# A change to a kernel

A Trainium2 kernel in raw Bass. Each change is traced through the code before it is run; then its result is given, and at the end why.

## The inputs

From the reference program:

~~~python
D_MODEL = 2048
BATCH = 1
SEQ = 256
DEPTH = 1
CHUNK = 64
PLE_DIM = 256
EPS = 1e-6
ATT_HEAD_DIM = 64
ATT_WIDTH = D_MODEL // 2
ATT_HEADS = ATT_WIDTH // ATT_HEAD_DIM
BAND_CHUNKS = 9
MAX_REL_DIST = 256
GLA_HEADS = 4
GLA_WIDTH = D_MODEL // 2
GLA_DV = GLA_WIDTH // GLA_HEADS
GLA_KEY_WIDTH = GLA_WIDTH // 2
GLA_DK = GLA_KEY_WIDTH // GLA_HEADS
GLA_GATE_RANK = 16
GLA_GATE_TAU = 16.0
MIX_WIDTH = ATT_WIDTH + GLA_WIDTH
IN_SPLITS = (ATT_WIDTH, ATT_WIDTH, ATT_WIDTH,
             GLA_KEY_WIDTH, GLA_KEY_WIDTH,
             GLA_WIDTH, GLA_WIDTH,
             GLA_GATE_RANK)
IN_PROJ_WIDTH = sum(IN_SPLITS)
D_FF = 5632
CONV_WIDTH = 3
HEAD_DIM = 64
A_Q_HEADS = 16
A_KV_HEADS = 4
A_GROUP = A_Q_HEADS // A_KV_HEADS
WINDOW = 128
B_HEADS = 16
BLOCK = 128
D_FF_2 = ((8 * D_MODEL // 3 + 255) // 256) * 256
A_Q_W = A_Q_HEADS * HEAD_DIM
A_KV_W = A_KV_HEADS * HEAD_DIM
B_W = B_HEADS * HEAD_DIM
IN_WIDTH = sum(IN_SPLITS_2)
_drawn_inputs = setup_inputs
def setup_inputs(seed=0):
    out = dict(first_inputs(seed))
    for name, value in second_inputs(seed + 1).items():
        if name != "x":
            out[name + "_2"] = value
    return out
def setup_inputs(seed=0):
    import zlib
    import numpy as np
    out = dict(_drawn_inputs(seed))
    spreads = {}
    factors = {'b_ffn_conv': 3.537,
     'norm_ple_w': 6.219,
     'norm_mix_g_2': 5.25,
     'sink_logits_2': 34.841,
     'norm_ffn_g_2': 4.071,
     'norm_final_g_2': 7.633}
    for name, (base, spread) in spreads.items():
        noise = np.random.default_rng([zlib.crc32(name.encode()), seed]).standard_normal(out[name].shape)
        drawn = base * np.exp(spread * noise) if base else spread * noise
        out[name] = __import__('jax').numpy.asarray(drawn.astype(out[name].dtype))
    for name, factor in factors.items():
        out[name] = (out[name] * factor).astype(out[name].dtype)
    return out
~~~

## The kernel

This version passes the check below. Parts that the changes do not touch are left out, as marked.

~~~python
from contextlib import ExitStack
import concourse.bass as bass
from concourse import mybir
F32 = mybir.dt.float32
F32R = mybir.dt.float32r
ACT = mybir.ActivationFunctionType
ALU = mybir.AluOpType
AXX = mybir.AxisListType.X
P = 128
T = 256
TB = T // P
D = 2048
KT = D // P
NT = 512
EPS = 1e-6
RING = 4
CHUNK_KT = 2
HD = 64
# ... lines 19 to 24 left out
GLA_DV = 256
GLA_KW = GLA_HEADS * GLA_DK
GLA_W = GLA_HEADS * GLA_DV
RANK = 16
TAU = 16.0
LOOK = 64
# ... lines 31 to 36 left out
FF = 5632
FKT = FF // P
# ... lines 39 to 54 left out
C_DOWN2 = C_UP2 + 2 * FF // NT * 8
C_END = C_DOWN2 + D // NT * FKT // 2
# ... lines 57 to 66 left out
A_DOWN2 = (A_UP2[0] + 11, A_UP2[1] + 11)
# ... lines 68 to 76 left out
N_IN1, N_F1, N_PLE, N_END1, N_IN2, N_F2, N_END2 = range(7)
QG_COL, KG_COL, VG_COL = 0, GLA_KW, 2 * GLA_KW
# ... lines 79 to 106 left out
def pair(v, p):
    return v[p] if isinstance(v, tuple) else v
def two_blocks_kernel(nc, x, p, norm_mix_w, w_in, rel_bias, w_gate_up, b_gate, gla_norm_w, w_out, norm_ffn_w,
# ... lines 110 to 112 left out
    with ctx:
        def sem(name):
            return ctx.enter_context(nc.semaphore(name))
        place = [nc.sbuf_base + (-nc.sbuf_base) % 64]
        def sb(name, shape, dt=F32, at=None):
            size = 4
            for n in shape[1:]:
                size *= n
            size += -size % 64
            if at is None:
                at = place[0]
                place[0] += size
            else:
                ends.append(at + size)
# ... lines 127 to 133 stand in the diff
        place[0] += -place[0] % 2048
        X = sb("X", [P, TB, D])
        stationary = place[0]
        AH = sb("AH", [P, KT, T], F32R)
        AL = sb("AL", [P, KT, T], F32R)
        WR = sb("WR", [P, RING, CHUNK_KT, NT])
        WH = sb("WH", [P, RING, CHUNK_KT, NT], F32R)
        WL = sb("WL", [P, RING, CHUNK_KT, NT], F32R)
        junk = sb("junk", [P, NT])
# ... lines 143 to 149 left out
        inv = sb("inv", [P, 7, TB])
        base = place[0] + (-place[0]) % 512
# ... lines 152 to 159 left out
        LA = sb("LA", [P, TB, GLA_KW], at=late_b)
# ... lines 161 to 172 left out
        QD = sb("QD", [P, GLA_HEADS, T], at=o2 + 8192)
        KI = sb("KI", [P, GLA_HEADS, T], at=o2 + 12288)
        ST = sb("ST", [P, 3, GLA_HEADS, GLA_DV], at=o2 + 16384)
        WGH = sb("WGH", [P, KT * RANK + P - RANK], F32R, at=o2 + 28672)
        WGL = sb("WGL", [P, KT * RANK + P - RANK], F32R, at=o2 + 30208)
# ... lines 178 to 193 left out
        BH = sb("BH", [P, FKT, T], F32R, at=base)
        BL = sb("BL", [P, FKT, T], F32R, at=base + FKT * T * 4)
# ... lines 196 to 203 left out
        fw2 = sb("fw2", [P, D], at=o3)
# ... lines 205 to 235 left out
        acc = ctx.enter_context(nc.psum_tensor("acc", [P, 2, TB, NT], F32))
        tp = ctx.enter_context(nc.psum_tensor("tp", [P, 4, NT], F32))
        def acc_bank(n):
            return acc[:, n // 2, n % 2, :]
        w_loaded = [sem(f"w_loaded{s}") for s in range(RING)]
        hi_done, lo_done, chunk_used = sem("hi_done"), sem("lo_done"), sem("chunk_used")
        acc_free = [sem("acc_free0"), sem("acc_free1")]
        turned, turned_hi, turned_lo = sem("turned"), sem("turned_hi"), sem("turned_lo")
        x_in = [sem(f"x_in{n}") for n in range(KT // CHUNK_KT)]
        x_scaled, squared, sums, mean, root, inv_ready = (
            sem("x_scaled"), sem("squared"), sem("sums"), sem("mean"), sem("root"), sem("inv_ready"))
        norm_first, norms_in, convs_in, masks, mask_step = sem("norm_first"), sem("norms_in"), sem("convs_in"), sem("masks"), sem("mask_step")
        bias_in, bias_masked = sem("bias_in"), sem("bias_masked")
        qk_turned, qk_copied, qk_copied_v = sem("qk_turned"), sem("qk_copied"), sem("qk_copied_v")
        s_full, s_read, s_max, s_neg, e_done, pt_full, pt_copied = (
            sem("s_full"), sem("s_read"), sem("s_max"), sem("s_neg"), sem("e_done"), sem("pt_full"),
            sem("pt_copied"))
        p_scaled = sem("p_scaled")
        rec_done = sem("rec_done")
        gate_in, gate_pad, gate_hi, gate_lo, gate_pe, gate_v = (
            sem("gate_in"), sem("gate_pad"), sem("gate_hi"), sem("gate_lo"), sem("gate_pe"), sem("gate_v"))
        gla_in, logit_full, logit_step, softplus, la_done = (
            sem("gla_in"), sem("logit_full"), sem("logit_step"), sem("softplus"), sem("la_done"))
        end_full, cum_full, end_exp, cum_exp, ke_done = (
            sem("end_full"), sem("cum_full"), sem("end_exp"), sem("cum_exp"), sem("ke_done"))
        g_turned, qk_decayed, upd_full, state_done = (
            sem("g_turned"), sem("qk_decayed"), sem("upd_full"), sem("state_done"))
        at_full, at_zero, at_copied, at_masked = sem("at_full"), sem("at_zero"), sem("at_copied"), sem("at_masked")
        og_full, og_squared, og_mean, og_root, og_inv, og_read, og_read_a, yg_done = (
            sem("og_full"), sem("og_squared"), sem("og_mean"), sem("og_root"), sem("og_inv"), sem("og_read"),
            sem("og_read_a"), sem("yg_done"))
        p_in, vec_turned, vec_ready = sem("p_in"), sem("vec_turned"), sem("vec_ready")
        u_turned, c_init, tap1, conv_done, gelu_done, h_ready, h_hi, h_lo = (
            sem("u_turned"), sem("c_init"), sem("tap1"), sem("conv_done"), sem("gelu_done"),
            sem("h_ready"), sem("h_hi"), sem("h_lo"))
        hb_turned, hb_hi, hb_lo, g_mul = sem("hb_turned"), sem("hb_hi"), sem("hb_lo"), sem("g_mul")
        fw_in, sk_in, kd_done, sink_set = sem("fw_in"), sem("sk_in"), sem("kd_done"), sem("sink_set")
        o_full, o_hi, o_lo = sem("o_full"), sem("o_hi"), sem("o_lo")
        z_full, m_done, z_read, ez_done, ln_done, sp_done, arg_full, a_done, stick_pv = (
            sem("z_full"), sem("m_done"), sem("z_read"), sem("ez_done"), sem("ln_done"), sem("sp_done"),
            sem("arg_full"), sem("a_done"), sem("stick_pv"))
        def slices_of(count):
            return lambda n: (acc_free[n % 2], pair(count, n % 2) + n // 2 + 1)
        def slices_scaled(first):
            return lambda n: (x_scaled, first + n + 1)
        masks_r = sem("masks_r")
        m_ready = sem("m_ready")
        weighted, scaled_act, scaled_dve = sem("weighted"), sem("scaled_act"), sem("scaled_dve")
# ... lines 284 to 290 stand in the diff
        def wide(v, shape):
            return v.to_broadcast(shape)
        def rows(w, kt, cols):
            return w[kt * P:(kt + CHUNK_KT) * P, cols].rearrange("(a p) n -> p a n", p=P)
        def by_row(v):
            return v.rearrange("(k p) -> k p", p=P)
        @block.sync
        def _(sp):
            def load(w, kt, cols, base, j, it=None, per=0):
                n = base + j
                first = it is None and n < RING
                at = n if it is None else n + per * it
                if not first:
                    sp.wait_ge(hi_done, at - RING + 1)
                    sp.wait_ge(lo_done, at - RING + 1)
                sp.dma_start(WR[:, n % RING], rows(w, kt, cols)).then_inc(w_loaded[n % RING], 16)
            def tile(w, col, nk, base, j0, it=None, per=0, kt0=0):
                for q in range(nk // CHUNK_KT):
                    load(w, kt0 + CHUNK_KT * q, bass.ds(col, NT), base, j0 + q, it, per)
            def plain(w, base, n0, n1):
                with sp.Fori(n0, n1) as n:
                    tile(w, n * NT, KT, base, 0, n, 8)
            sp.dma_start(norm_rows[0:KT, :], by_row(norm_mix_w)).then_inc(norm_first, 16)
            for n in range(KT // CHUNK_KT):
                cols = slice(n * T, (n + 1) * T)
                sp.dma_start(X[:, :, cols], x[:, cols].rearrange("(a p) n -> p a n", p=P)).then_inc(x_in[n], 16)
                load(w_in, CHUNK_KT * n, slice(QG1, QG1 + NT), C_IN1, n)
            def queries_and_keys(n, i):
                for q in range(KT // CHUNK_KT):
                    j = C_IN1 + 8 * n + q
                    sp.wait_ge(hi_done, j - RING + 1)
                    sp.wait_ge(lo_done, j - RING + 1)
                    for t, col in enumerate((QA1, KA1)):
                        cols = slice(col + i * (NT // 2), col + (i + 1) * (NT // 2))
                        sp.dma_start(WR[:, j % RING, :, t * (NT // 2):(t + 1) * (NT // 2)],
                                     rows(w_in, CHUNK_KT * q, cols)).then_inc(w_loaded[j % RING], 16)
# ... lines 327 to 334 left out
            with sp.Fori(0, FF // NT) as n:
                tile(w_up, n * NT, KT, C_UP1, 0, n, 16)
                tile(w_up, n * NT + FF, KT, C_UP1, 8, n, 16)
            with sp.Fori(0, D // NT // 2) as n:
                for half in range(2):
                    tile(w_down, n * (2 * NT) + half * NT, FKT, C_DOWN1, half * FKT // 2, n, FKT)
# ... lines 341 to 343 left out
            plain(w_in2, C_IN2, 0, 8704 // NT)
            with sp.Fori(0, D // NT) as n:
                tile(w_bra, n * NT, KT // 2, C_BR, 0, n, 8)
                tile(w_brb, n * NT, KT // 2, C_BR, 4, n, 8)
            plain(w_out2, C_OUT2, 0, D // NT)
            with sp.Fori(0, FF // NT) as n:
                tile(w_up2, n * NT, KT, C_UP2, 0, n, 16)
                tile(w_up2, n * NT + FF, KT, C_UP2, 8, n, 16)
# ... lines 352 to 362 stand in the diff
            pool.wait_ge(mask_step, 1)
            pool.affine_select(out=ident[:], in_=ident[:], compare_op=ALU.not_equal, fill=1.0, base=0,
                               pattern=[[-1, P]], channel_multiplier=1).then_inc(masks, 1)
            for n, w in enumerate((norm_ffn_w, norm_ple_w, norm_mix_g2, norm_ffn_g2, final_w)):
                pool.dma_start(norm_rows[(n + 1) * KT:(n + 2) * KT, :], by_row(w)).then_inc(norms_in, 16)
            pool.dma_start(norm_rows[6 * KT:, :], by_row(gla_norm_w)).then_inc(norms_in, 16)
            for tap in range(3):
                pool.dma_start(conv_rows[:, tap], by_row(w_conv[tap])).then_inc(convs_in, 16)
# ... lines 371 to 388 left out
            pool.wait_ge(chunk_used, 3)
# ... lines 390 to 392 left out
            pool.wait_ge(chunk_used, 20)
# ... lines 394 to 404 left out
            pool.wait_ge(chunk_used, C_PROJ)
# ... lines 406 to 414 left out
                               pattern=[[1, 2 * P]], channel_multiplier=-1).then_inc(kd_done, 1)
            pool.wait_ge(acc_free[0], A_IN2 + 2)
            for tb in range(TB):
                for twin in range(2):
                    pool.tensor_copy(KD[:, tb, :, twin, :], PQ[:, tb, KA2:KA2 + KV_HEADS * HD]
                                     .rearrange("p (g d) -> p g d", d=HD)).then_inc(kd_done, 1)
            pool.wait_ge(hb_lo, 2 * (FF // NT))
# ... lines 422 to 446 stand in the diff
                for g in gs:
                    n = group + g
                    if every:
                        pe.wait_ge(*ready(g))
                    elif ready is not None and g % 2 == 0:
                        pe.wait_ge(*ready(g // 2))
                    if n >= 4:
                        pe.wait_ge(turned_lo, n - 3)
                    for k in range(2):
                        for tb in range(TB):
                            mm = pe.transpose(tp[:, n % 4, k * T + tb * P:k * T + (tb + 1) * P],
                                              src(2 * g + k, tb), ident[:])
                    mm.then_inc(turned, 1)
            def x_cols(kt, tb):
                return X[:, tb, kt * P:(kt + 1) * P]
            def turn_ahead(src, group, ready, q0):
                def go(q):
                    if q0 <= q < q0 + 4:
                        turn(src, group, [q - q0], ready)
                return go
            def turned_tile(src, group, H, L, nk, base, a, count, ready=None, ahead=False, also=None):
                if not ahead:
                    turn(src, group, range(4), ready)
                def rest(q):
                    if also is not None:
                        also(q)
                    if q < 4 and nk == KT:
                        turn(src, group, [4 + q], ready)
# ... lines 475 to 484 stand in the diff
                    tile(H, L, KT, base, 8 * n, n % 2, pair(count, n % 2) + n // 2,
                         between=after if n == D // NT - 1 else None)
            def half(h):
                return slice((h % 2) * HD, (h % 2 + 1) * HD)
            def scores(p, g, Q, K, k_at):
                for a, b, c in ((0, P, P), (P, T, T)):
                    for h in (2 * p, 2 * p + 1):
                        o = tp[:, banks(p)[h % 2], a:a + c]
                        mm = pe.matmul(o, Q[half(h), p, a:b], K[half(h), k_at(h), 0:c], start=True, stop=True)
                        if a:
                            mm.then_inc(s_full, 1)
            def turn_weights(p, g, B, extra=0):
                pe.wait_ge(p_scaled, 2 * g + 2)
                for h in range(2):
                    for b in range(3):
                        col = b * P + (extra if b else 0)
                        mm = pe.transpose(tp[:, banks(p)[h], b * P:(b + 1) * P], B[:, h, col:col + P], ident[:])
                    mm.then_inc(pt_full, 1)
            def weigh(p, B, v_of):
                o = tp[:, banks(p)[0], :]
                for kb in range(TB):
                    for h in range(2):
                        mm = pe.matmul(o[half(h), kb * P:T], v_of(2 * p + h, kb), B[:, h, kb * T:kb * T + T - kb * P],
                                       start=(kb == 0), stop=(kb == 1), skip_group_check=True)
                mm.then_inc(o_full, 1)
# ... lines 510 to 512 left out
            def turn_convs(q):
# ... lines 514 to 520 left out
                for n in range(4):
                    mm = pe.transpose(acc_bank(2)[:, n * 2 * FKT:(n + 1) * 2 * FKT], conv_rows[:, n, :],
                                      ident[0:2 * FKT, 0:2 * FKT])
                mm.then_inc(vec_turned, 1)
# ... lines 525 to 532 left out
            def turn_four(m, block_of, bank):
                for b in range(4):
                    mm = pe.transpose(tp[:, bank, b * P:(b + 1) * P], block_of(b // TB, b % TB), ident[:])
                mm.then_inc(qk_turned, 1)
# ... lines 537 to 541 left out
            def gate_logits():
                pe.wait_ge(gate_lo, 1)
                for k in range(KT):
                    cols = slice(k * RANK, k * RANK + P)
                    pe.matmul(tp[:, 0, 0:T], WGH[:, cols], AH[:, k], start=(k == 0), stop=False)
                    pe.matmul(tp[:, 0, 0:T], WGH[:, cols], AL[:, k], start=False, stop=False)
                    mm = pe.matmul(tp[:, 0, 0:T], WGL[:, cols], AH[:, k], start=False, stop=(k == KT - 1))
                mm.then_inc(gate_pe, 1)
            def gla_slot(s):
                if s == GATE_SLOT:
                    gate_logits()
                elif s == UP_SLOT:
                    pe.wait_ge(gate_v, 1)
                    pe.wait_ge(gla_in, 32)
                    for tb in range(TB):
                        mm = pe.matmul(tp[:, 2 + tb, :], glT[:, tb * P:(tb + 1) * P], wgu[:], start=True, stop=True)
                    mm.then_inc(logit_full, 1)
                elif s == DECAY_SLOT:
                    pe.wait_ge(masks, 6)
                    pe.wait_ge(la_done, 1)
                    for tb in range(TB):
                        mm = pe.matmul(tp[:, tb, :], tri_gt[:], LA[:, tb, :], start=True, stop=True)
                    mm.then_inc(end_full, 1)
                elif s == DECAY_SLOT + 1:
                    for tb in range(TB):
                        for h in range(GLA_HEADS):
                            mm = pe.matmul(tp[:, 2 + h // 2, (h % 2) * T + tb * P:(h % 2) * T + (tb + 1) * P],
                                           LA[:, tb, h * P:(h + 1) * P], tri_le[:], start=True, stop=True)
                    mm.then_inc(cum_full, 1)
                elif GTURN_SLOT <= s < GTURN_SLOT + GLA_HEADS:
# ... lines 572 to 576 left out
                    for m, col in enumerate((QG_COL, KG_COL)):
                        for tb in range(TB):
                            mm = pe.transpose(tp[:, h, m * T + tb * P:m * T + (tb + 1) * P],
                                              P1[:, tb, col + h * P:col + (h + 1) * P], ident[:])
                    mm.then_inc(g_turned, 1)
                elif s in (STATE_SLOT, STATE_SLOT + 1):
# ... lines 583 to 586 left out
                    for h in range(2 * (s - STATE_SLOT), 2 * (s - STATE_SLOT) + 2):
                        for c in range(2):
                            rows_c = slice(c * LOOK, (c + 1) * LOOK)
                            mm = pe.matmul(tp[:, 2 * c + h // 2, (h % 2) * GLA_DV:(h % 2 + 1) * GLA_DV],
# ... lines 591 to 593 left out
                    mm.then_inc(upd_full, 1)
                elif s == STATE_SLOT + 3:
                    pe.wait_ge(state_done, GLA_HEADS)
                    for h in range(GLA_HEADS):
                        mm = pe.matmul(tp[:, h // 2, (h % 2) * GLA_DV:(h % 2 + 1) * GLA_DV],
# ... lines 599 to 602 left out
                elif s == ATTN_SLOT:
                    pe.wait_ge(state_done, 2 * GLA_HEADS)
                    for tb in range(TB):
                        for h in range(GLA_HEADS):
                            cols = slice(tb * P, (tb + 1) * P)
                            mm = pe.matmul(tp[:, 2 + tb, h * P:(h + 1) * P], KI[:, h, cols], QD[:, h, cols],
                                           start=True, stop=True)
                    mm.then_inc(at_full, 1)
                elif OUT_SLOT <= s < OUT_SLOT + 4:
# ... lines 612 to 615 left out
                    for h in range(2 * hs, 2 * hs + 2):
# ... lines 617 to 620 left out
                        for half_ in range(2):
# ... lines 622 to 624 left out
                            mm = pe.matmul(o[half_ * LOOK:(half_ + 1) * LOOK, :],
# ... lines 626 to 658 left out
            for n in range(1, GATE1 // NT):
                tile(AH, AL, KT, C_IN1 + 8 * n, 0, n % 2, A_IN1 + n // 2,
                     between=lambda q: in1_slot(8 * n + q))
# ... lines 662 to 664 left out
            def turn_u(a, it, first):
                def go(q):
# ... lines 667 to 671 left out
                    for fb in range(4):
                        for tb in range(TB):
                            mm = pe.transpose(tp[:, 2 * a + fb // 2, (fb % 2) * T + tb * P:(fb % 2) * T + (tb + 1) * P],
# ... lines 675 to 695 left out
            for n in range(D // NT):
                tile(BH, BL, FKT, C_DOWN1, n * FKT // 2, n % 2, A_DOWN1 + n // 2,
                     between={0: last_u, D // NT - 1: turn_p}.get(n))
# ... lines 699 to 780 left out
            for n in range(W_TILE, S_TILE):
                tile(XH, XL, KT, C_IN2, 8 * n, n % 2, A_IN2 + n // 2,
                     between=lambda q: window_slot(8 * (n - W_TILE) + q))
            for n in range(S_TILE, IN2_TILES):
                tile(XH, XL, KT, C_IN2, 8 * n, n % 2, A_IN2 + n // 2,
                     between=lambda q: stick_slot(8 * (n - S_TILE) + q))
# ... lines 787 to 798 left out
            tile(AH, AL, KT // 2, C_BR + 8 * n, 4, 1, A_BR[1] + n, kt0=KT // 2,
                 between=turn_ahead(m_cols, G_M2, slices_merged, 0))
            four_tiles(m_cols, G_M2, MH, ML, C_OUT2, A_OUT2, slices_merged, ahead=True,
                       after=turn_ahead(x_cols, G_F2, slices_of(A_OUT2), 2))
            def turn_h(it, first):
                def go(q):
# ... lines 805 to 807 left out
                    if not first:
                        pe.wait_ge(hb_lo, 2 * it)
                    for fb in range(4):
                        for tb in range(TB):
                            mm = pe.transpose(tp[:, fb // 2, (fb % 2) * T + tb * P:(fb % 2) * T + (tb + 1) * P],
                                              HB[:, tb, fb * P:(fb + 1) * P], ident[:])
                        if fb % 2:
                            mm.then_inc(hb_turned, 1)
# ... lines 816 to 818 left out
            tile(AH, AL, KT, C_UP2, 16, 0, A_UP2[0] + 1, between=turn_h(0, True))
            tile(AH, AL, KT, C_UP2, 24, 1, A_UP2[1] + 1)
            with pe.Fori(2, FF // NT) as i:
                tile(AH, AL, KT, C_UP2, 0, 0, A_UP2[0], i, 16, between=turn_h(i - 1, False))
                tile(AH, AL, KT, C_UP2, 8, 1, A_UP2[1], i, 16)
            def last_h(q):
                turn_h(FF // NT - 1, False)(q)
                if q == (FKT - 4) // CHUNK_KT - 1:
                    pe.wait_ge(hb_lo, 2 * (FF // NT))
# ... lines 828 to 834 stand in the diff
                for j in js:
                    n = base + j
                    if n >= C_END:
                        continue
                    at = n if it is None else n + per * it
                    act.wait_ge(w_loaded[n % RING], 16 * landed(n) if it is None
                                else 16 * landed(n) + 16 * (per // RING) * it)
                    if it is not None or n >= RING:
                        act.wait_ge(chunk_used, at - RING + 1)
                    act.activation(WH[:, n % RING], WR[:, n % RING], ACT.Copy).then_inc(hi_done, 1)
            def turn(H, group, gs, w=None):
                for g in gs:
                    n = group + g
                    act.wait_ge(turned, n + 1)
                    if w is None:
                        last = act.activation(H[:, 2 * g:2 * g + 2, :].rearrange("p a t -> p (a t)"), tp[:, n % 4, :],
                                              ACT.Copy)
                    else:
                        for k in range(2):
                            last = act.activation(H[:, 2 * g + k, :], tp[:, n % 4, k * T:(k + 1) * T], ACT.Copy,
                                                  scale=gain(w, 2 * g + k))
                    last.then_inc(turned_hi, 1)
# ... lines 857 to 862 stand in the diff
                        k = 8 * norm + 2 * n + tb
                        if k:
                            act.wait_ge(squared, k)
                        act.activation(junk[:], X[:, tb, n * NT:(n + 1) * NT], ACT.Square,
                                       accum_out=ss[:, tb, n:n + 1]).then_inc(squared, 1)
            def sqrt_of(norm):
                act.wait_ge(mean, norm + 1)
                act.activation(sroot[:], smean[:], ACT.Sqrt).then_inc(root, 1)
            def hi_and_turn(base, j0, H, group, gs, w=None):
                for g in gs:
                    hi(base, [j0 + g - gs[0]])
                    turn(H, group, [g], w)
            def start(base, H, group, w, ready, norm, done=0):
                for n in range(4):
                    hi_and_turn(base, 4 + n, H, group, [4 + n], w)
                    if n >= done:
                        squares(ready, norm, [n])
                if done:
                    hi(base, [8])
                sqrt_of(norm)
            def plain(base, n_it, per=16):
# ... lines 884 to 896 left out
            def exps(n, h, S, B, M, R, extra=0):
# ... lines 898 to 901 left out
                act.activation(B[:, n % 2, 0:mid], S[:, n % 2, 0:mid], ACT.Exp, bias=M[:, h, 0:1],
                               accum_out=R[:, h, 0:1])
                act.activation(B[:, n % 2, mid:3 * P + 2 * extra], S[:, n % 2, mid:3 * P + 2 * extra], ACT.Exp,
                               bias=M[:, h, 1:2], accum_out=R[:, h, 1:2]).then_inc(e_done, 1)
            def copy_weights(p, g, B):
                for h in range(2):
# ... lines 908 to 910 left out
                    act.activation(B[:, h, :], tp[:, banks(p)[h], 0:3 * P], ACT.Copy).then_inc(pt_copied, 1)
            def out_hi(H, kt, p, g):
                act.wait_ge(o_full, g + 1)
                act.activation(H[:, kt, :], tp[:, banks(p)[0], 0:T], ACT.Copy).then_inc(o_hi, 1)
            def copy_pair(Q, K, m, p, bank):
                if m % 2 == 0:
                    act.wait_ge(qk_turned, m + 1)
                    act.activation(Q[:, p, :], tp[:, bank, 0:T], ACT.Copy, scale=HD ** -0.5)
                    act.activation(K[:, p, :], tp[:, bank, T:2 * T], ACT.Copy).then_inc(qk_copied, 1)
            def gla_slot(s):
                if s == GATE_SLOT - 3:
                    act.wait_ge(masks, 6)
                    act.activation(ident_r[:], ident[:], ACT.Copy)
                    act.activation(mask_r[:], neg_mask[:], ACT.Copy).then_inc(masks_r, 1)
                elif s == GATE_SLOT - 2:
                    act.wait_ge(gate_in, 16)
                    act.wait_ge(gate_pad, 1)
                    act.activation(WGH[:, 0:KT * RANK], WG[:].rearrange("p k n -> p (k n)"), ACT.Copy).then_inc(gate_hi, 1)
# ... lines 929 to 959 left out
                elif OUT_SLOT <= s < OUT_SLOT + 4:
                    tb, hs = divmod(s - OUT_SLOT, 2)
                    act.wait_ge(og_full, s - OUT_SLOT + 1)
                    for h in range(2 * hs, 2 * hs + 2):
# ... lines 964 to 966 left out
                        act.activation(junk[:, 0:GLA_DV], tp[:, 2 * tb + hs, (h % 2) * GLA_DV:(h % 2 + 1) * GLA_DV],
                                       ACT.Square, accum_out=osq[:, tb, h:h + 1]).then_inc(og_squared, 1)
# ... lines 969 to 971 left out
                elif s in (ROOT_SLOT, ROOT_SLOT + 1):
                    hs = s - ROOT_SLOT
                    act.wait_ge(og_inv, 1)
                    for h in range(2 * hs, 2 * hs + 2):
                        last = act.activation(P1[:, 1, VG_COL + h * GLA_DV:VG_COL + (h + 1) * GLA_DV],
                                              tp[:, 2 + hs, (h % 2) * GLA_DV:(h % 2 + 1) * GLA_DV], ACT.Copy,
                                              scale=oiv[:, 1, h:h + 1])
# ... lines 979 to 1082 left out
            def copy_window(q):
                m = PAIRS + q
                if q in (0, 2):
                    act.wait_ge(qk_turned, m + 1)
                    act.activation(QT2[:, 2 * q:2 * q + 2, :].rearrange("p a t -> p (a t)"), tp[:, q, :], ACT.Copy,
                                   scale=HD ** -0.5).then_inc(qk_copied, 1)
                elif q == 4:
                    act.wait_ge(qk_turned, m + 1)
                    act.activation(KT2[:, 0:2, :].rearrange("p a t -> p (a t)"), tp[:, q - 4, :],
                                   ACT.Copy).then_inc(qk_copied, 1)
# ... lines 1093 to 1111 left out
            def gates(n):
                a = (S_TILE + n) % 2
                act.wait_ge(chunk_used, C_IN2 + 8 * (S_TILE + n + 1))
                if n == 4:
                    act.wait_ge(o_full, 2 * PAIRS)
                for tb in range(TB):
                    last = act.activation(PG[:, tb, n * NT:(n + 1) * NT], acc[:, a, tb, :], ACT.Sigmoid,
                                          scale=inv[:, N_IN2, tb:tb + 1])
# ... lines 1120 to 1153 left out
            def up2(it, split):
                split(range(8, 12))
                act.wait_ge(inv_ready, N_F2 + 1)
                act.wait_ge(chunk_used, C_UP2 + 8 + 16 * it)
                for tb in range(TB):
                    s = act.activation(SG[:, tb, :], acc[:, 0, tb, :], ACT.Silu, scale=inv[:, N_F2, tb:tb + 1])
# ... lines 1160 to 1162 left out
                for b in range(2):
                    act.wait_ge(hb_turned, 2 * it + b + 1)
                    act.activation(BH[:, bass.ds(it * 4 + 2 * b, 2), :].rearrange("p a t -> p (a t)"), tp[:, b, :],
                                   ACT.Copy).then_inc(hb_hi, 1)
                split(range(22, 24))
            with act.Fori(0, FF // NT) as i:
                up2(i, lambda js: hi(C_UP2, js, i, 16))
            act.preload_act_table_set("sqrt_and_others")
            hi(C_DOWN2, range(8, 4 + FKT // 2))
            for n in range(1, D // NT):
                hi(C_DOWN2 + n * (FKT // 2), range(4, 8))
                squares(slices_of(A_DOWN2), N_END2, [n - 1])
                hi(C_DOWN2 + n * (FKT // 2), range(8, 4 + FKT // 2))
# ... lines 1176 to 1189 stand in the diff
                for j in js:
                    n = base + j
                    if n >= C_END:
                        continue
                    at = n if it is None else n + per * it
                    dve.wait_ge(hi_done, at + 1)
                    dve.tensor_tensor(WL[:, n % RING], WR[:, n % RING], WH[:, n % RING].bitcast(F32),
                                      ALU.subtract).then_inc(lo_done, 1)
            def turn(H, L, group, gs, w=None):
                for g in gs:
                    n = group + g
                    dve.wait_ge(turned_hi, n + 1)
                    if w is None:
                        last = dve.tensor_tensor(L[:, 2 * g:2 * g + 2, :].rearrange("p a t -> p (a t)"), tp[:, n % 4, :],
                                                 H[:, 2 * g:2 * g + 2, :].bitcast(F32).rearrange("p a t -> p (a t)"),
                                                 ALU.subtract)
                    else:
                        for k in range(2):
                            last = dve.scalar_tensor_tensor(
                                L[:, 2 * g + k, :], tp[:, n % 4, k * T:(k + 1) * T], gain(w, 2 * g + k),
# ... lines 1210 to 1216 stand in the diff
                dve.wait_ge(root, n + 1)
                dve.reciprocal(inv[:, n, :], sroot[:]).then_inc(inv_ready, 1)
                dve.wait_ge(inv_ready, n + 1)
            def scaled(dst, a, base, it, n):
                dve.wait_ge(chunk_used, base + 8 * (a + 1) + 16 * it)
                for tb in range(TB):
                    last = dve.tensor_scalar(dst(tb), acc[:, a, tb, :], inv[:, n, tb:tb + 1], None, ALU.mult)
                last.then_inc(acc_free[a], 1)
            def residual(n, a, end, it=0, per=0):
                dve.wait_ge(chunk_used, end + per * it)
                for tb in range(TB):
                    xs = X[:, tb, bass.ds(n * NT, NT)]
                    last = dve.tensor_tensor(xs, acc[:, a, tb, :], xs, ALU.add)
                last.then_inc(acc_free[a], 1)
            def lo_and_turn(base, j0, H, L, group, gs, w=None):
                for g in gs:
                    lo(base, [j0 + g - gs[0]])
                    turn(H, L, group, [g], w)
            def residuals(base, per, last, first=4):
                for n in range(D // NT):
                    if n < D // NT - 1:
                        lo(base + n * per, range(4 if n else first, 4 + per))
                    else:
# ... lines 1240 to 1245 stand in the diff
            dve.tensor_copy(vec[:, 0:KT], acc_bank(3)[:, 0:KT]).then_inc(vec_ready, 1)
            for n in range(8):
                turn(AH, AL, G_X1, [n], 0)
                lo(C_IN1, [n])
            norm(N_IN1)
            lo(C_IN1, range(8, 10))
            dve.wait_ge(vec_turned, 2)
            dve.tensor_copy(gnw[:], acc_bank(3)[:, 6 * KT:6 * KT + GLA_DV // P]).then_inc(gnw_in, 1)
            dve.tensor_copy(vec[:, KT:6 * KT], acc_bank(3)[:, KT:6 * KT]).then_inc(vec_ready, 1)
            dve.tensor_copy(vec[:, 6 * KT:], acc_bank(2)[:, 0:8 * FKT]).then_inc(acc_free[1], 1)
            dve.wait_ge(vec_ready, 2)
            dve.tensor_tensor(nw[:, 3, :], nw[:, 3, :], nw[:, 5, :], ALU.mult).then_inc(vec_ready, 1)
# ... lines 1258 to 1260 left out
            def copy_pair(Q, K, m, p, bank):
                if m % 2:
                    dve.wait_ge(qk_turned, m + 1)
                    dve.tensor_scalar(Q[:, p, :], tp[:, bank, 0:T], HD ** -0.5, None, ALU.mult)
                    dve.tensor_copy(K[:, p, :], tp[:, bank, T:2 * T]).then_inc(qk_copied_v, 1)
            def normalise(n, h, B, R, C, extra=0):
# ... lines 1267 to 1271 left out
                dve.tensor_scalar(B[:, n % 2, mid:mid + T], B[:, n % 2, mid:mid + T], C[:, h, 1:2], None,
                                  ALU.mult).then_inc(p_scaled, 1)
# ... lines 1274 to 1277 left out
            def state(c, h, bank):
# ... lines 1279 to 1282 left out
                else:
                    dve.scalar_tensor_tensor(ST[:, c, h, :], ST[:, c - 1, h, :], EB[:, h, (c + 1) * LOOK - 1:(c + 1) * LOOK],
                                             upd, ALU.mult, ALU.add).then_inc(state_done, 1)
            def gla_slot(s):
# ... lines 1287 to 1293 left out
                elif s == UP_SLOT:
                    dve.wait_ge(gla_in, 32)
                    dve.wait_ge(logit_full, 1)
                    for tb in range(TB):
                        dve.scalar_tensor_tensor(LG[:, tb, :], tp[:, 2 + tb, :], inv[:, N_IN1, tb:tb + 1], bgb[:],
                                                 ALU.mult, ALU.add).then_inc(logit_step, 1)
# ... lines 1300 to 1310 left out
                elif s == DECAY_SLOT + 2:
                    dve.wait_ge(end_exp, 1)
                    dve.tensor_tensor(KE[:], KE[:], P1[:, :, KG_COL:KG_COL + GLA_KW], ALU.mult).then_inc(ke_done, 1)
                elif GTURN_SLOT <= s < GTURN_SLOT + GLA_HEADS:
# ... lines 1315 to 1317 left out
                    dve.scalar_tensor_tensor(QD[:, h, :], tp[:, h, 0:T], GLA_DK ** -0.5, EB[:, h, :], ALU.mult,
                                             ALU.mult).then_inc(qk_decayed, 1)
                    dve.tensor_tensor(KI[:, h, :], tp[:, h, T:2 * T], EN[:, h, :], ALU.mult).then_inc(qk_decayed, 1)
# ... lines 1321 to 1332 left out
                elif s == OUT_SLOT + 3:
                    dve.wait_ge(og_squared, 2 * GLA_HEADS)
                    dve.tensor_scalar(osm[:], osq[:], 1.0 / GLA_DV, EPS, ALU.mult, ALU.add).then_inc(og_mean, 1)
# ... lines 1336 to 1346 left out
            def maxima(h):
# ... lines 1348 to 1360 left out
                dve.tensor_scalar(nmax[:, h, :], rmax[:, h, :], -1.0, None, ALU.mult).then_inc(s_neg, 1)
            def yg(n):
                i = n - R_TILES[0]
                cols = slice(VG_COL + i * NT, VG_COL + (i + 1) * NT)
# ... lines 1365 to 1458 left out
            def gated(n):
                dve.wait_ge(acc_free[n % 2], A_PLE + n // 2 + 1)
                cols = slice(n * NT, (n + 1) * NT)
# ... lines 1462 to 1475 left out
            for n in range(D // NT):
                lo(C_IN2, [9 + n])
                cols = slice(n * NT, (n + 1) * NT)
# ... lines 1479 to 1497 left out
            def window_maxima(h):
# ... lines 1499 to 1512 left out
                dve.tensor_scalar(nmax2[:, h, :], rmax2[:, h, :], -1.0, None, ALU.mult).then_inc(s_neg, 1)
            def copy_window(q):
                m = PAIRS + q
                if q in (1, 3):
                    dve.wait_ge(qk_turned, m + 1)
                    dve.tensor_scalar(QT2[:, 2 * q:2 * q + 2, :].rearrange("p a t -> p (a t)"), tp[:, q, :],
                                      HD ** -0.5, None, ALU.mult).then_inc(qk_copied_v, 1)
# ... lines 1520 to 1547 left out
            def softplus_argument(h):
# ... lines 1549 to 1553 left out
                dve.scalar_tensor_tensor(SE[:, i, :], SM[:, i, :], -2.0, z, ALU.mult, ALU.add).then_inc(z_read, 1)
# ... lines 1555 to 1572 left out
            def merge(n, second, first=None):
                ga, gb = PG[:, :, bass.ds(n * NT, NT)], PG[:, :, bass.ds(n * NT + D, NT)]
                dve.wait_ge(chunk_used, 8 * n + (C_BR + 4))
                dve.tensor_tensor(ga, acc[:, 0] if first is None else first, ga, ALU.mult).then_inc(acc_free[0], 1)
                second()
                dve.wait_ge(chunk_used, 8 * n + (C_BR + 8))
                dve.tensor_tensor(gb, acc[:, 1], gb, ALU.mult).then_inc(acc_free[1], 1)
# ... lines 1580 to 1592 left out
            def up2(it, split):
                split(range(8, 20))
                dve.wait_ge(chunk_used, C_UP2 + 16 + 16 * it)
# ... lines 1596 to 1601 left out
                for b in range(2):
                    dve.wait_ge(hb_hi, 2 * it + b + 1)
                    cols = bass.ds(it * 4 + 2 * b, 2)
                    dve.tensor_tensor(BL[:, cols, :].rearrange("p a t -> p (a t)"), tp[:, b, :],
                                      BH[:, cols, :].bitcast(F32).rearrange("p a t -> p (a t)"),
                                      ALU.subtract).then_inc(hb_lo, 1)
                split(range(22, 24))
            with dve.Fori(0, FF // NT) as i:
                up2(i, lambda js: lo(C_UP2, js, i, 16))
            for n in range(D // NT):
                if n == 0:
                    lo(C_DOWN2, range(8, 4 + FKT // 2))
                else:
                    lo(C_DOWN2 + n * (FKT // 2), range(4, 12))
                    if n == 1:
                        dve.wait_ge(fg_in, 16)
                    dve.wait_ge(squared, 8 * N_END2 + 2 * n)
                    xs = X[:, :, (n - 1) * NT:n * NT]
                    dve.tensor_tensor(xs, xs, wide(fw2[:, None, (n - 1) * NT:n * NT], [P, TB, NT]),
                                      ALU.mult).then_inc(weighted, 1)
# ... lines 1622 to 1644 stand in the diff
          'w_out_2', 'norm_ffn_g_2', 'w_ffn_in_2', 'w_ffn_down_2', 'norm_final_g_2']
def kernel(**inputs):
    import numpy as _np
    import concourse.bacc as _bacc
    from concourse import mybir as _mybir
    from concourse.bass_utils import run_bass_kernel_spmd as _run
    nc = _bacc.Bacc("TRN2", target_bir_lowering=False, num_devices=1)
    arrays, args = {}, []
# ... lines 1653 to 1662 left out
~~~

## The check

Each version is built for the chip and then run in the instruction-level simulator with its race detector on. The run must end, and the outputs must be finite and agree with the reference within bounds. A version can fail by a data race, a semaphore race, a deadlock, NaN or inf, wrong values, a read of memory that it has not written, or a refusal by the build. The simulator fills memory that was never written with NaN and refuses most reads of bytes that still belong to an earlier tile. The race detector takes semaphore waits and drains, with what follows from them, as order. Queue order serves between TensorE's matmuls and transposes, except in the row-tile case below; on another engine it does not order a compute instruction's write after an earlier compute instruction's read, whatever the distance. It also counts as data races, when nothing orders them, two engines on one PSUM bank and 32-partition quadrant, reads included; two matmuls from different row tiles of one tiling mode into one bank and quadrant; and two Pool instructions in which different Q7 cores both read or both write the same 16 partitions, the cores being counted from each operand's start partition. A wait on an engine's compute instruction covers its earlier compute instructions. Most reads of SBUF or PSUM bytes last written under another tensor's name are refused, padding included.

## Change 1, to the kernel above

~~~diff
--- before.py
+++ after.py
@@ -127,7 +127,7 @@
             return nc.alloc_sbuf_tensor_at(name, shape, dt, offset=at)
         ends = []
         vec = sb("vec", [P, 6 * KT + 4 * 2 * FKT])
-        ss = sb("ss", [P, TB, 4])
+        ss = sb("ss", [P, TB, 5])
         ssum = sb("ssum", [P, TB])
         nw = vec[:, 0:6 * KT].rearrange("p (n k) -> p n k", k=KT)
         cw = vec[:, 6 * KT:].rearrange("p (n k) -> p n k", k=2 * FKT)
@@ -284,7 +284,8 @@
         inv_both, gnw_in = sem("inv_both"), sem("gnw_in")
         def evacuated(n):
             return acc_free[n % 2], A_IN1 + n // 2 + 1
-        fg_in, out_done, last_added = sem("fg_in"), sem("out_done"), sem("last_added")
+        fg_in, out_done, last_added, early_rows, sums_clear = (
+            sem("fg_in"), sem("out_done"), sem("last_added"), sem("early_rows"), sem("sums_clear"))
         block = ctx.enter_context(nc.Block())
         def gain(w, kt):
             return gnw[:, kt % 2:kt % 2 + 1] if w is gnw else nw[:, w, kt:kt + 1]
@@ -352,11 +353,12 @@
             with sp.Fori(0, D // NT // 2) as n:
                 for half in range(2):
                     tile(w_down2, n * (2 * NT) + half * NT, FKT, C_DOWN2, half * FKT // 2, n, FKT)
-            for n, ready, count in ((0, scaled_act, 1), (3, scaled_dve, 1), (1, scaled_act, 2), (2, scaled_dve, 2)):
-                sp.wait_ge(ready, count)
-                sp.dma_start(out[:, n * NT:(n + 1) * NT].rearrange("(a p) n -> p a n", p=P),
-                             X[:, :, n * NT:(n + 1) * NT]).then_inc(out_done, 16)
-            sp.wait_ge(out_done, 16 * (D // NT))
+            for n, ready, count in ((0, scaled_act, 0), (3, scaled_dve, 0), (1, scaled_act, 2), (2, scaled_dve, 2)):
+                for tb in range(TB):
+                    sp.wait_ge(ready, count + tb + 1)
+                    sp.dma_start(out[tb * P:(tb + 1) * P, n * NT:(n + 1) * NT],
+                                 X[:, tb, n * NT:(n + 1) * NT]).then_inc(out_done, 16)
+            sp.wait_ge(out_done, 16 * TB * (D // NT))
         @block.gpsimd
         def _(pool):
             pool.memset(ident[:], 0.0).then_inc(mask_step, 1)
@@ -422,25 +424,31 @@
             pool.dma_start(fw2[:], final_g2.partition_broadcast(P)).then_inc(fg_in, 16)
         @block.tensor
         def _(pe):
-            def chunk(H, L, kt, base, j, a, first, last, it=None, per=0, into=acc):
+            def chunk(H, L, kt, base, j, a, first, last, it=None, per=0, into=acc, by_rows=False):
                 n = base + j
                 pe.wait_ge(lo_done, (n if it is None else n + per * it) + 1)
-                for k in range(CHUNK_KT):
-                    for tb in range(TB):
-                        cols = slice(tb * P, (tb + 1) * P)
-                        o, s = into[:, a, tb, :] if into is acc else into[:, tb, :], n % RING
-                        begin, end = first and k == 0, last and k == CHUNK_KT - 1
-                        pe.matmul(o, H[:, kt + k, cols], WH[:, s, k], start=begin, stop=False)
-                        pe.matmul(o, H[:, kt + k, cols], WL[:, s, k], start=False, stop=False)
-                        mm = pe.matmul(o, L[:, kt + k, cols], WH[:, s, k], start=False, stop=end)
+                places = [(k, tb) for k in range(CHUNK_KT) for tb in range(TB)]
+                if by_rows:
+                    places.sort(key=lambda place: place[1])
+                for k, tb in places:
+                    cols = slice(tb * P, (tb + 1) * P)
+                    o, s = into[:, a, tb, :] if into is acc else into[:, tb, :], n % RING
+                    begin, end = first and k == 0, last and k == CHUNK_KT - 1
+                    pe.matmul(o, H[:, kt + k, cols], WH[:, s, k], start=begin, stop=False)
+                    pe.matmul(o, H[:, kt + k, cols], WL[:, s, k], start=False, stop=False)
+                    mm = pe.matmul(o, L[:, kt + k, cols], WH[:, s, k], start=False, stop=end)
+                    if by_rows and (k, tb) == (CHUNK_KT - 1, 0):
+                        mm.then_inc(early_rows, 1)
                 mm.then_inc(chunk_used, 1)
-            def tile(H, L, nk, base, j0, a, count, it=None, per=0, each=1, kt0=0, between=None, groups=None, into=acc):
+            def tile(H, L, nk, base, j0, a, count, it=None, per=0, each=1, kt0=0, between=None, groups=None, into=acc,
+                     last_by_rows=False):
                 if into is acc:
                     pe.wait_ge(acc_free[a], count if it is None else count + each * it)
                 for q in range(nk // CHUNK_KT):
                     if groups is not None:
                         pe.wait_ge(turned_lo, groups + kt0 // 2 + q + 1)
-                    chunk(H, L, kt0 + CHUNK_KT * q, base, j0 + q, a, q == 0, q == nk // CHUNK_KT - 1, it, per, into)
+                    chunk(H, L, kt0 + CHUNK_KT * q, base, j0 + q, a, q == 0, q == nk // CHUNK_KT - 1, it, per, into,
+                          last_by_rows and q == nk // CHUNK_KT - 1)
                     if between is not None:
                         between(q)
             def turn(src, group, gs, ready=None, every=False):
@@ -475,10 +483,6 @@
                     elif q < 2:
                         turn(src, group, [4 + 2 * q, 5 + 2 * q], ready)
                 tile(H, L, nk, base, 0, a, count, groups=group, between=rest)
-            def loop_tiles(H, L, base, count, i0, i1, nk):
-                with pe.Fori(i0, i1) as i:
-                    tile(H, L, nk, base, 0, 0, pair(count, 0), i, nk)
-                    tile(H, L, nk, base, nk // 2, 1, pair(count, 1), i, nk)
             def four_tiles(src, group, H, L, base, count, ready=None, ahead=False, after=None):
                 turned_tile(src, group, H, L, KT, base, 0, pair(count, 0), ready, ahead)
                 for n in range(1, D // NT):
@@ -828,7 +832,8 @@
             pe.wait_ge(hb_lo, 2 * (FF // NT) - 2)
             tile(BH, BL, FKT, C_DOWN2, 0, 0, A_DOWN2[0], between=last_h)
             tile(BH, BL, FKT, C_DOWN2, FKT // 2, 1, A_DOWN2[1])
-            loop_tiles(BH, BL, C_DOWN2, A_DOWN2, 1, 2, FKT)
+            tile(BH, BL, FKT, C_DOWN2, FKT, 0, A_DOWN2[0] + 1)
+            tile(BH, BL, FKT, C_DOWN2, 3 * FKT // 2, 1, A_DOWN2[1] + 1, last_by_rows=True)
         @block.scalar
         def _(act):
             def hi(base, js, it=None, per=0):
@@ -857,6 +862,8 @@
             def squares(ready, norm, slices=range(4)):
                 for n in slices:
                     act.wait_ge(*ready(n))
+                    if norm == 0 and n == 0:
+                        act.wait_ge(sums_clear, 1)
                     if norm and n == 0:
                         act.wait_ge(sums, norm)
                     for tb in range(TB):
@@ -1176,14 +1183,16 @@
             act.wait_ge(last_added, 1)
             act.wait_ge(squared, 8 * N_END2 + 6)
             act.activation(junk[:], X[:, 0, D - NT:], ACT.Square, accum_out=ss[:, 0, 3:4]).then_inc(squared, 1)
+            act.wait_ge(last_added, 2)
+            act.wait_ge(squared, 8 * N_END2 + 7)
+            act.activation(junk[:, 0:T], X[:, 1, D - NT:D - T], ACT.Square, accum_out=ss[:, 1, 3:4]).then_inc(squared, 1)
             sqrt_of(N_END2)
             act.wait_ge(inv_ready, N_END2 + 1)
             act.wait_ge(weighted, 3)
             for n in range(2):
                 for tb in range(TB):
                     xs = X[:, tb, n * NT:(n + 1) * NT]
-                    last = act.activation(xs, xs, ACT.Copy, scale=inv[:, N_END2, tb:tb + 1])
-                last.then_inc(scaled_act, 1)
+                    act.activation(xs, xs, ACT.Copy, scale=inv[:, N_END2, tb:tb + 1]).then_inc(scaled_act, 1)
         @block.vector
         def _(dve):
             def lo(base, js, it=None, per=0):
@@ -1210,7 +1219,7 @@
                                 H[:, 2 * g + k, :].bitcast(F32), ALU.mult, ALU.subtract)
                     last.then_inc(turned_lo, 1)
             def norm(n):
-                dve.wait_ge(squared, 8 * (n + 1))
+                dve.wait_ge(squared, 8 * (n + 1) + (1 if n == N_END2 else 0))
                 dve.tensor_reduce(ssum[:], ss[:], AXX, ALU.add).then_inc(sums, 1)
                 dve.wait_ge(sums, n + 1)
                 dve.tensor_scalar(smean[:], ssum[:], 1.0 / D, EPS, ALU.mult, ALU.add).then_inc(mean, 1)
@@ -1240,6 +1249,7 @@
                         last()
                     residual(n, n % 2, base + (n + 1) * per)
             dve.memset(smean[:], 0.0).then_inc(acc_free[0], 1)
+            dve.memset(ss[:], 0.0).then_inc(sums_clear, 1)
             dve.memset(WGH[:, KT * RANK:].bitcast(F32), 0.0)
             dve.memset(WGL[:, KT * RANK:].bitcast(F32), 0.0).then_inc(gate_pad, 1)
             dve.wait_ge(vec_turned, 1)
@@ -1622,23 +1632,24 @@
                     lo(C_DOWN2 + n * (FKT // 2), range(12, 4 + FKT // 2))
                 if n < D // NT - 1:
                     residual(n, n % 2, C_DOWN2 + (n + 1) * (FKT // 2))
-            dve.wait_ge(chunk_used, C_END)
+            dve.wait_ge(early_rows, 1)
             for tb in range(TB):
+                if tb:
+                    dve.wait_ge(chunk_used, C_END)
                 xs = X[:, tb, D - NT:]
                 dve.tensor_tensor(xs, acc[:, 1, tb, :], xs, ALU.add).then_inc(last_added, 1)
             dve.wait_ge(last_added, 2)
-            xs = X[:, 1, D - NT:]
-            dve.scalar_tensor_tensor(WR[:, 0, 0, :], xs, 1.0, xs, ALU.mult, ALU.mult,
-                                     accum_out=ss[:, 1, 3:4]).then_inc(squared, 1)
+            xs = X[:, 1, D - T:]
+            dve.scalar_tensor_tensor(WR[:, 0, 0, 0:T], xs, 1.0, xs, ALU.mult, ALU.mult,
+                                     accum_out=ss[:, 1, 4:5]).then_inc(squared, 1)
             norm(N_END2)
             for tb in range(TB):
                 xs = X[:, tb, 3 * NT:]
-                last = dve.scalar_tensor_tensor(xs, xs, inv[:, N_END2, tb:tb + 1], fw2[:, 3 * NT:], ALU.mult, ALU.mult)
-            last.then_inc(scaled_dve, 1)
+                dve.scalar_tensor_tensor(xs, xs, inv[:, N_END2, tb:tb + 1], fw2[:, 3 * NT:], ALU.mult,
+                                         ALU.mult).then_inc(scaled_dve, 1)
             for tb in range(TB):
                 xs = X[:, tb, 2 * NT:3 * NT]
-                last = dve.tensor_scalar(xs, xs, inv[:, N_END2, tb:tb + 1], None, ALU.mult)
-            last.then_inc(scaled_dve, 1)
+                dve.tensor_scalar(xs, xs, inv[:, N_END2, tb:tb + 1], None, ALU.mult).then_inc(scaled_dve, 1)
 _NAMES = ['x', 'p', 'norm_mix_w', 'w_in', 'att_rel_bias', 'w_gla_gate_up', 'b_gla_gate', 'gla_norm_w', 'w_out',
           'norm_ffn_w', 'w_ffn_up', 'w_ffn_conv', 'b_ffn_conv', 'w_ffn_down', 'norm_ple_w', 'w_ple_gate',
           'w_ple_proj', 'final_norm_w', 'norm_mix_g_2', 'w_in_2', 'sink_logits_2', 'w_branch_a_2', 'w_branch_b_2',
~~~

### Trace

1. The hunks, in diff order.
 - `ss` goes from `[P, TB, 4]` to `[P, TB, 5]`.
 - Semaphores `early_rows` and `sums_clear` are added.
 - Output DMAs are split per row block: eight DMAs, with final wait `16 * TB * 4`.
 - `chunk` and `tile` gain a row-ordered mode, with an increment of `early_rows`.
 - `loop_tiles` is removed and two unrolled tiles stand in its place.
 - `squares` waits on `sums_clear` for norm 0.
 - ScalarE gains a second final square into `junk[:, 0:T]` and `ss[:, 1, 3:4]`. Its scalings increment `scaled_act` one by one.
 - `norm` waits for one more `squared` at N_END2.
 - VectorE gains a memset of `ss`. It waits on `early_rows`, squares only the last 256 columns into `ss[:, 1, 4:5]`, and increments `scaled_dve` per block.

2. Space of `ss`. The old size is 4·2·4 = 32 bytes, padded to 64. The new one is 4·2·5 = 40 bytes, also padded to 64. No later address moves.

3. Who writes column 4 before `tensor_reduce(ssum[:], ss[:], ...)` first reads it? `dve.memset(ss[:], 0.0).then_inc(sums_clear, 1)` does, under the same name. Could the memset overwrite a sum? ScalarE waits for `sums_clear` 1 before slice 0 of norm 0, and its later squares follow. The reduce waits for `squared` 8, whose increments come after that wait, so memset before reduce is ordered too. For norms 0 to 5 column 4 adds 0. At norm 6, `ss[:, 0, 4]` is still 0 and `ss[:, 1, 4]` is written. The values hold.

4. Unrolled tiles. The old loop had one trip, i = 1, with per = 44, giving chunks C_DOWN2+44.. and +66.. and counts `A_DOWN2[a] + 1`. The new calls use j0 = 44 and 66 with the same counts. The ring slot was n % 4 with 44 % 4 = 0, so slots agree. The last chunk is C_DOWN2+87, and C_END = C_DOWN2 + 4·44/2 = C_DOWN2+88, so `chunk_used` ends at C_END.

5. Row order. Sorting (0,0),(0,1),(1,0),(1,1) by tb is stable and gives (0,0),(1,0),(0,1),(1,1). In the last chunk `first` is False, so no start flag falls mid-group. The stop flag still falls at k = 1 for each tb. `early_rows` rises on (1,0), the last write of `acc[:, 1, 0, :]`. The other chunks keep their order.

6. Does VectorE reading `acc[:, 1, 0, :]` collide with TensorE? TensorE is then writing `acc[:, 1, 1, :]`. Each `[NT]` of F32 is 2 KiB, one bank, so the banks differ. The PSUM page of the Trainium skill states that different banks run clean. The tb = 1 add waits for `chunk_used` C_END. Both adds increment `last_added` from one engine in order, so ScalarE's wait for 1 means the tb = 0 add.

7. Output DMAs. ScalarE scales n = 0 (counts 1, 2), then n = 1 (3, 4). VectorE scales n = 3 (1, 2), then n = 2 (3, 4). SyncE waits for count+tb+1, which is 1, 2 / 1, 2 / 3, 4 / 3, 4. Each DMA reads exactly the block just counted. Eight DMAs give 128 = 16·2·4.

8. Coverage of the final squares. ScalarE takes `X[:, 1, D - NT:D - T]`, columns 1536 to 1791. VectorE takes `X[:, 1, D - T:]`, 1792 to 2047. These are disjoint and complete, and the two accumulators are different columns. VectorE's junk target `WR[:, 0, 0, 0:T]` is written after C_END, when all uses of the slot are over. The operands are SBUF F32, as before.

9. Now the count of `squared` at the end. Six norms give 48. ScalarE's slices 0, 1, 2 bring it to 54. Then:
 - ScalarE: `act.wait_ge(last_added, 1)`, `act.wait_ge(squared, 8 * N_END2 + 6)` (54), square S1 into all of `junk`, +1.
 - ScalarE: `act.wait_ge(last_added, 2)`, `act.wait_ge(squared, 8 * N_END2 + 7)` (55), square S2 into `junk[:, 0:T]`, +1.
 - VectorE: `dve.wait_ge(last_added, 2)`, its square V, `.then_inc(squared, 1)`.
 - VectorE: `norm` waits for 48 + 8 + 1 = 57.
 The total is 54 + 3 = 57, so nothing hangs and the reduce sees all three.

10. Can the wait for 54 be met by V instead of ScalarE's own sixth square? VectorE waited at n = 3 for `squared` 8·6 + 2·3 = 54 before its last weighting, ahead of V. V therefore comes after 54 is reached. That wait has one meaning.

11. Can the wait for 55 be met by two different increments? From 54, S1 may give 55, and V may give 55. S1 needs `last_added` 1; V needs `last_added` 2. Nothing in V's path waits for S1: VectorE's steps between are `early_rows`, `chunk_used` C_END and its own adds, none issued by ScalarE after S1. `chunk_used` C_END depends on ScalarE's `hi` work, all of it before S1. S2's wait for `last_added` 2 comes from VectorE and says nothing about S1. So with S1 still in flight, V's increment can make 55, and S2 is released.

12. What that wait was guarding: S1 writes `junk[:, 0:512]` and S2 writes `junk[:, 0:256]`, both on ScalarE. The chain in `squares` gives each such pair its own `squared` wait. Here the wait for 55 no longer proves that S1 completed. In likely timing S1, started at `last_added` 1, finishes before V, so the values would be right. The order is still not established by the semaphore. The old code had no wait between 54 and 56, so the two unordered increments could not be confused.

13. Ranking. Every other place closes: columns, banks, output counts and slots. The certain fault is the ScalarE wait for `squared` 55, which either S1 (ScalarE) or V (VectorE) can satisfy. It follows from the program's structure on every schedule. The overlap on `junk` is its consequence and might be named as a data race instead. The forecast is a semaphore race, with finite and correct values had the run been allowed to end.

Verdict before the run: it fails with a semaphore race (chance of passing: 8 in 100).

### Result

The version failed with a semaphore race.

~~~text
SemaphoreRace: Activation (I-14223) waits for semaphore $121 squared >= 55, which can be met by Activation (I-14220) (incremented it to 55) and also by DVE (I-16770) (incremented it to 56): on hardware the wait may pass after either.
~~~

## Trying a fix

Steps 11 and 13 found this. I-14220 is the ScalarE square into `ss[:, 0, 3:4]`, I-14223 the one waiting for `squared` 55, and I-16770 VectorE's square. One cure is for VectorE's increment to leave `squared`; counting it on `last_added` keeps the squares overlapping.

~~~diff
--- before.py
+++ after.py
@@ -1220,5 +1220,5 @@
                     last.then_inc(turned_lo, 1)
             def norm(n):
-                dve.wait_ge(squared, 8 * (n + 1) + (1 if n == N_END2 else 0))
+                dve.wait_ge(squared, 8 * (n + 1))
                 dve.tensor_reduce(ssum[:], ss[:], AXX, ALU.add).then_inc(sums, 1)
                 dve.wait_ge(sums, n + 1)
@@ -1642,5 +1642,6 @@
             xs = X[:, 1, D - T:]
             dve.scalar_tensor_tensor(WR[:, 0, 0, 0:T], xs, 1.0, xs, ALU.mult, ALU.mult,
-                                     accum_out=ss[:, 1, 4:5]).then_inc(squared, 1)
+                                     accum_out=ss[:, 1, 4:5]).then_inc(last_added, 1)
+            dve.wait_ge(last_added, 3)
             norm(N_END2)
             for tb in range(TB):
~~~

Only ScalarE now raises `squared`: 54, 55, 56, each square behind the one before, and `norm` waits for 56. VectorE's square raises `last_added` to 3 after its own wait for 2, so ScalarE's waits for 1 and 2 cannot count it. The wait for 3 orders that square before the reduce and the scaling of `X`. The remaining risk is a second fault in the split outputs or row order, hidden by the first; their counts close. Chance of passing: 90 in 100.

The patched version passed the check.

The pass confirms that moving VectorE's square off `squared` is enough; the patched version was not run on a chip. The patch cures the fault and gives up no overlap: `norm` still follows all three tail squares, now by two waits in place of one total. "Only ScalarE now raises `squared`" holds for the printed lines and rests otherwise on left-out ones. No other printed wait needs the same mending.

## Why change 1 failed

The deciding rule is that of a wait for at least a count: an increment it did not count is safe if ordered after the wait, or after the increments that it counted. VectorE's square was ordered after neither. Before the change no wait stood between 54 and the full total of 56, so either order served.

On a chip an early pass looks harmless: `last_added` 2 guards the read of `X`, the sums go to separate columns, and nothing printed reads `junk` afterwards. The Trainium skill's TensorE page calls ScalarE's queue strict FIFO. Only the checker objects (not run on a chip).

The trace in hindsight. The forecast was right, and step 11 decided it: the message names the pair found there. Recounted: 6·8 + 6 = 54, and three increments gave 57; chunk offsets 44 and 66 match the removed loop's single trip; eight output DMAs give 128. In the patched version `squared` ends at 56 and `last_added` at 3. It passes with the `ss` column, row order, split DMAs and unrolled tiles unchanged, which settles those doubts for the checker only. Two points rest partly on left-out lines: the calls of `squares` for the first six norms, which step 9 counts as 48, and for norm 0, which step 3 takes to begin with slice 0. The printed `k = 8 * norm + 2 * n + tb` and the wait in `norm` agree with both.

To carry over. When two engines increment one semaphore, check each wait below the full total. An increment that the wait does not count, but that could meet it in place of a counted one, must be ordered after the wait, or after the increments that it counts. If it is ordered after neither and the wait can also be met by it, it is a semaphore race, even where the wait guards only a scratch buffer.
